# A change to a kernel

A Trainium2 kernel in Tile. Each change is traced through the code before it is run; then its result is given, and at the end why.

## The inputs

From the reference program:

~~~python
D_MODEL = 2048
BATCH = 1
SEQ = 256
DEPTH = 1
CHUNK = 64
Q_BLOCK = 128
MIX_WIDTH = D_MODEL
DIFF_HEADS = 4
DIFF_QK_DIM = 128
DIFF_V_DIM = 2 * DIFF_QK_DIM
DIFF_WIDTH = DIFF_HEADS * DIFF_V_DIM
GMLP_CHUNK = 128
GMLP_GROUPS = 8
GMLP_GROUP_DIM = 128
GMLP_WIDTH = GMLP_GROUPS * GMLP_GROUP_DIM
IN_DIM = 3 * DIFF_HEADS * 2 * DIFF_QK_DIM // 2 * 2 // 2 * 1 + 0
IN_DIM = 2 * (DIFF_HEADS * 2 * DIFF_QK_DIM) + DIFF_WIDTH + 2 * GMLP_WIDTH
NUM_BUCKETS = 32
MAX_DISTANCE = 128
FFN_HIDDEN = ((8 * D_MODEL // 3 + 255) // 256) * 256
PLE_DIM = 256
EPS = 1e-6
NEG_INF = -1e30
N_META = 16
POOL_WIDTH = D_MODEL
POOL_WINDOWS = (2, 4, 8, 16)
N_POOL_GROUPS = len(POOL_WINDOWS)
POOL_GROUP = POOL_WIDTH // N_POOL_GROUPS
CONV_WIDTH = D_MODEL
CONV_K = 3
N_BRANCHES = 2
FFN_HIDDEN_2 = ((8 * D_MODEL // 3 + 255) // 256) * 256
IN_PROJ_WIDTH = POOL_WIDTH + 3 * CONV_WIDTH + N_BRANCHES * D_MODEL
_drawn_inputs = setup_inputs
def setup_inputs(seed=0):
    out = dict(first_inputs(seed))
    for name, value in second_inputs(seed + 1).items():
        if name != "x":
            out[name + "_2"] = value
    return out
def setup_inputs(seed=0):
    import zlib
    import numpy as np
    out = dict(_drawn_inputs(seed))
    spreads = {}
    factors = {'lambda_k1': 2.957,
     'lambda_q2': 2.884,
     'gmlp_ln_b': 7.168,
     'norm_mix_g_2': 2.977,
     'b_gate_2': 8.0,
     'pool_scale_2': 30.933,
     'norm_ffn_g_2': 14.984,
     'norm_final_g_2': 7.719}
    for name, (base, spread) in spreads.items():
        noise = np.random.default_rng([zlib.crc32(name.encode()), seed]).standard_normal(out[name].shape)
        drawn = base * np.exp(spread * noise) if base else spread * noise
        out[name] = __import__('jax').numpy.asarray(drawn.astype(out[name].dtype))
    for name, factor in factors.items():
        out[name] = (out[name] * factor).astype(out[name].dtype)
    return out
~~~

## The kernel

This version passes the check below.

~~~python
import contextlib
import math
import numpy as np
import concourse.bass as bass
import concourse.tile as tile
from concourse import mybir
F32 = mybir.dt.float32
F32R = mybir.dt.float32r
I32 = mybir.dt.int32
AF = mybir.ActivationFunctionType
ALU = mybir.AluOpType
AX = mybir.AxisListType
P = 128
T = 256
D = 2048
KD = D // P
META = 16
TM = META + T
H = 4
HID = 5632
BLOCKS = (16, 16, 12)
EPS = 1e-6
NEG = -1e30
STEP = 1024
CHUNK = 2048
AHEAD = 3
RAW_BUFS = 4
COLS = {}
_n = 0
for _name, _w in (
    ("attn_g", 16), ("ffn_g", 16), ("fin_g", 16), ("mix_g2", 16), ("ffn_g2", 16),
    ("pool_s", 16), ("b_gate", 32), ("conv", 48), ("fin_g2", 16), ("subln", 2), ("lam", 4),
    ("ln_g", 8), ("ln_b", 8),
):
    COLS[_name] = (_n, _n + _w)
    _n += _w
NCOLS = _n
def plan():
    units = []
    def a(kind, w, c0, kt, k0=0, nc=256, **kw):
        units.append(dict(kind=kind, w=w, c0=c0, kt=kt, k0=k0, nc=nc, **kw))
    for j in range(2):
        a("v", "w_in", 2048 + 512 * j, 16, nc=512, j=j)
    for j in range(2):
        a("zg", "w_in", 4096 + 512 * j, 16, nc=512, j=j)
    for h in range(H):
        a("q", "w_in", 256 * h, 16, h=h)
        a("k", "w_in", 1024 + 256 * h, 16, h=h)
    for p in range(4):
        a("zu", "w_in", 3072 + 256 * p, 16, p=p)
    for p in range(8):
        a("out", "w_out", 256 * p, 16, p=p)
    t0 = 0
    for b, n in enumerate(BLOCKS):
        for p in range(n // 2):
            c = t0 * P + 256 * p
            a("w1", "ffn_w1", c, 16, p=p)
            a("w3", "ffn_w3", c, 16, p=p)
        for p in range(8):
            a("w2", "ffn_w2", 256 * p, n, k0=t0 * P, p=p, last=b == len(BLOCKS) - 1)
        t0 += n
    for p in range(8):
        a("up", "pl_w_up", 256 * p, 2, p=p)
        a("gate", "pl_w_gate", 256 * p, 16, p=p)
    for g in range(4):
        for q in range(2):
            a("u2", "w_in_2", 512 * g + 256 * q, 16, g=g, p=2 * g + q)
        for q in range(2):
            a("ga2", "w_in_2", 8192 + 512 * g + 256 * q, 16, p=2 * g + q)
        for q in range(2):
            a("pool2", "pool_w_2", 256 * q, 4, k0=512 * g, g=g, p=2 * g + q)
    for p in range(8):
        a("gc2", "w_in_2", 4096 + 256 * p, 16, p=p)
        a("v2", "w_in_2", 6144 + 256 * p, 16, p=p)
        a("gb2", "w_in_2", 2048 + 256 * p, 16, p=p)
    for p in range(8):
        a("gbr2", "w_in_2", 10240 + 256 * p, 16, p=p)
    for p in range(8):
        a("conv2", "conv_out_w_2", 256 * p, 16, p=p)
    for p in range(8):
        a("o2", "w_o_2", 256 * p, 16, p=p)
    t0 = 0
    for b, n in enumerate(BLOCKS):
        for p in range(n // 2):
            c = t0 * P + 256 * p
            a("w1b", "w_gate_up_2", c, 16, p=p)
            a("w3b", "w_gate_up_2", HID + c, 16, p=p)
        for p in range(8):
            a("w2b", "w_down_2", 256 * p, n, k0=t0 * P, p=p, last=b == len(BLOCKS) - 1)
        t0 += n
    steps = []
    for u in units:
        per = min(STEP // u["nc"], u["kt"])
        u["steps"] = u["kt"] // per
        for i in range(u["steps"]):
            steps.append(dict(u=u, i=i, kt=i * per, nk=per, size=per * u["nc"]))
    chunks = []
    for n, s in enumerate(steps):
        if n < 2 or not chunks or chunks[-1]["size"] + s["size"] > CHUNK or n == 2:
            off = chunks[-1]["off"] + P * chunks[-1]["size"] if chunks else 0
            chunks.append(dict(off=off, size=0))
        s["chunk"], s["at"] = len(chunks) - 1, chunks[-1]["size"]
        chunks[-1]["size"] += s["size"]
    return units, steps, chunks
def t5_buckets():
    rel = np.arange(-255, 128)
    n = np.abs(rel)
    edges = [8, 12, 16, 23, 32, 46, 64, 91]
    large = np.zeros_like(n) + 7
    for e in edges:
        large += n >= e
    return np.where(rel > 0, 16, 0) + np.where(n < 8, n, np.minimum(large, 15))
class Kernel:
    def __init__(self, tc, a, out):
        self.tc, self.nc, self.a, self.out = tc, tc.nc, a, out
        self.units, self.steps, self.chunks = plan()
    def col(self, name, i, n=1):
        o = COLS[name][0] + i
        return self.cols[:, o:o + n]
    def tmp(self, shape, tag, bufs=2, dt=F32):
        return self.tp.tile(shape, dt, tag=tag, name=tag, bufs=bufs)
    def misc(self):
        return self.pm.tile([P, 512], F32, tag="misc", name="misc", bufs=2)
    def rsqrt(self, m, out):
        v = self.nc.vector
        t = self.tmp([P, META], "ct", 1)[:, :m.shape[1]]
        v.tensor_scalar(t.bitcast(I32), m.bitcast(I32), 1, None, ALU.logical_shift_right)
        v.tensor_scalar(out.bitcast(I32), t.bitcast(I32), -1, 0x5F3759DF, ALU.mult, ALU.add)
        for _ in range(3):
            v.tensor_tensor(t, out, out, ALU.mult)
            v.scalar_tensor_tensor(t, t, -0.5, m, ALU.mult, ALU.mult)
            v.scalar_tensor_tensor(out, t, 1.5, out, ALU.add, ALU.mult)
    def few(self, name, n=2):
        return self.tmp([P, META], name, 2)[:, :n]
    def sums(self, parts):
        m = self.misc()
        for tt in range(2):
            for i, (x, w) in enumerate(parts):
                self.nc.tensor.matmul(m[:, 2 * tt:2 * tt + 2], x[:, tt * P:(tt + 1) * P], self.sel[:, w],
                                      start=i == 0, stop=i == len(parts) - 1)
        return m[:, 0:4].rearrange("p (t s) -> p s t", s=2)
    def root(self, m, scale):
        a, r = self.few("ca"), self.few("cr")
        self.nc.vector.tensor_scalar(a, m, scale, EPS, ALU.mult, ALU.add)
        self.rsqrt(a, r)
        return r
    def diagonal(self, r):
        d = self.tmp([P, 2, P], "dg", 2)
        for tt in range(2):
            self.nc.vector.tensor_scalar(d[:, tt], self.ident, r[:, tt:tt + 1], None, ALU.mult)
        return d
    def spread(self, d):
        m = self.misc()
        self.nc.tensor.matmul(m[:, :T].rearrange("p (a b) -> p a b", b=P), self.ones, d, start=True, stop=True)
        return m[:, :T]
    def norm_at(self, n, parts, scale, dst):
        w = {}
        def first():
            w["m"] = self.sums(parts())
        def second():
            w["r"] = self.root(w["m"][:, 0], scale)
            w["d"] = self.diagonal(w["r"])
        def third():
            self.nc.scalar.activation(dst, self.spread(w["d"]), AF.Copy)
        for i, fn in enumerate((first, second, third)):
            self.later(n + i, fn)
        return w
    def both(self, x, w=0):
        return [(x[:, 0], w), (x[:, 1], w)]
    def square_last(self):
        sq = self.tmp([P, 2, T], "sq")
        self.nc.scalar.activation(sq, self.h[7], AF.Square)
        return sq
    def bc(self, ap, n):
        return ap.unsqueeze(1).to_broadcast([P, n, ap.shape[-1]])
    def split(self, hi, lo, src):
        self.nc.scalar.activation(hi, src, AF.Copy)
        self.nc.vector.tensor_tensor(lo, src, hi.bitcast(F32), ALU.subtract)
    def split_scaled(self, hi, lo, src, g):
        self.nc.scalar.activation(hi, src, AF.Identity, scale=g)
        self.nc.vector.scalar_tensor_tensor(lo, src, g, hi.bitcast(F32), ALU.mult, ALU.subtract)
    def xs_mv(self, kt):
        return self.xs[kt // 2][:, kt % 2]
    def gs_mv(self, kt, a=META):
        return self.gs[kt // 2][:, kt % 2, :, a:]
    def gs_x(self, p):
        return self.gs[p][:, :, :, META:]
    def split_pair(self, d, src):
        self.split(d[:, :, 0], d[:, :, 1], src)
    def load(self, c):
        ch = self.chunks[c]
        t = self.wp.tile([P, CHUNK], F32, tag="raw", name="raw", bufs=RAW_BUFS)
        n = ch["size"]
        src = self.a["w"][ch["off"]:ch["off"] + P * n].rearrange("(p l) -> p l", l=n)
        self.nc.sync.dma_start(t[:, :n], src)
        self.raw[c] = t
    def split_step(self, n):
        s = self.steps[n]
        src = self.raw[s["chunk"]][:, s["at"]:s["at"] + s["size"]]
        hi = self.wp.tile([P, STEP], F32R, tag="hi", name="hi", bufs=AHEAD + 1)[:, :s["size"]]
        lo = self.wp.tile([P, STEP], F32R, tag="lo", name="lo", bufs=AHEAD + 1)[:, :s["size"]]
        self.split(hi, lo, src)
        s["hi"] = hi.rearrange("p (k c) -> p k c", c=s["u"]["nc"])
        s["lo"] = lo.rearrange("p (k c) -> p k c", c=s["u"]["nc"])
    def acc(self):
        return self.pa.tile([P, 2, 512], F32, tag="acc", name="acc", bufs=3)
    def mm(self, n):
        s = self.steps[n]
        u = s["u"]
        if s["i"] == 0:
            u["ps"] = self.acc()
        if u is self.units[-1]:
            u.setdefault("all", []).append(s)
            return
        ps, hi, lo = u["ps"], s["hi"], s["lo"]
        kind = u["kind"]
        matmul = self.nc.tensor.matmul
        for j in range(s["nk"]):
            kt = s["kt"] + j
            first, last = kt == 0, kt == u["kt"] - 1
            if kind in ("v", "zg"):
                for tt in range(2):
                    x = self.xs_mv(kt)
                    xh, xl = (x[:, i, tt * P:(tt + 1) * P] for i in range(2))
                    matmul(ps[:, tt, :], xh, hi[:, j, :], start=first, stop=False)
                    matmul(ps[:, tt, :], xh, lo[:, j, :], start=False, stop=False)
                    matmul(ps[:, tt, :], xl, hi[:, j, :], start=False, stop=last)
                continue
            for m in range(2):
                self.mm_one(u, s, j, m)
    def mm_one(self, u, s, j, m):
        kind, ps, hi, lo = u["kind"], u["ps"], s["hi"], s["lo"]
        matmul = self.nc.tensor.matmul
        kt = s["kt"] + j
        first, last = kt == 0, kt == u["kt"] - 1
        wh = hi[:, j, m * P:(m + 1) * P]
        wl = lo[:, j, m * P:(m + 1) * P]
        if kind in ("u2", "gc2", "v2"):
            a = 0 if kind == "u2" else META - 2
            x = self.gs_mv(kt, a)
            o = ps[:, m, 0:TM - a]
            matmul(o, wh, x[:, 0, :], start=first, stop=False)
            matmul(o, wh, x[:, 1, :], start=False, stop=False)
            matmul(o, wl, x[:, 0, :], start=False, stop=last)
            return
        x = self.src[kind](u, kt)
        matmul(ps[:, m, :], wh, x, start=first, stop=False)
        matmul(ps[:, m, T:], wl, x[:, 0, :], start=False, stop=last)
    def whole(self, ps, out):
        b = self.tmp([P, 2, T], "half")
        self.nc.scalar.activation(b, ps[:, :, T:], AF.Copy)
        self.nc.vector.tensor_tensor(out, ps[:, :, :T], b, ALU.add)
    def whole_r(self, ps, out, r):
        self.whole(ps, out)
        self.nc.vector.tensor_tensor(out, out, self.bc(r, 2), ALU.mult)
    def add_residual(self, ps, p):
        h = self.h[p]
        self.nc.vector.tensor_tensor(h, ps[:, :, :T], h, ALU.add)
        self.nc.vector.tensor_tensor(h, ps[:, :, T:], h, ALU.add)
    def squares(self, p, acc):
        h = self.h[p]
        if p == 0:
            self.nc.gpsimd.tensor_tensor(acc, h, h, ALU.mult)
        else:
            sq = self.tmp([P, 2, T], "sq")
            self.nc.gpsimd.tensor_tensor(sq, h, h, ALU.mult)
            self.nc.gpsimd.tensor_tensor(acc, acc, sq, ALU.add)
    def at(self, n, fn):
        self.hooks.setdefault(n, []).append(fn)
    def run(self):
        tc, nc = self.tc, self.nc
        with contextlib.ExitStack() as ctx:
            pool = lambda name, **kw: ctx.enter_context(tc.tile_pool(name=name, bufs=1, **kw))
            self.wp, self.cp, self.tp = pool("weights"), pool("const"), pool("temps")
            self.pa = pool("pacc", space=bass.MemoryType.PSUM)
            self.pm = pool("pmisc", space=bass.MemoryType.PSUM)
            ctx.enter_context(tc.manual_schedule())
            self.raw, self.hooks = {}, {}
            self.src = {}
            xs = lambda u, kt: self.xs_mv(kt)
            gs = lambda u, kt: self.gs_mv(kt)
            for k in ("q", "k", "zu", "w1", "w3", "gate", "conv2", "w1b", "w3b"):
                self.src[k] = xs
            for k in ("out", "w2", "ga2", "gb2", "gbr2", "o2", "w2b"):
                self.src[k] = gs
            self.src["up"] = lambda u, kt: self.pt[:, kt]
            self.src["pool2"] = lambda u, kt: self.xs_mv(4 * u["g"] + kt)
            self.block1 = tc.tile_pool(name="block1", bufs=1)
            self.b1 = self.block1.__enter__()
            self.prologue()
            loaded = 0
            n_steps = len(self.steps)
            for n in range(-AHEAD, n_steps):
                ahead = n + AHEAD
                if ahead < n_steps:
                    while loaded < len(self.chunks) and loaded < self.steps[ahead]["chunk"] + RAW_BUFS:
                        for fn in self.hooks.pop(("load", loaded), []):
                            fn()
                        self.load(loaded)
                        loaded += 1
                    for fn in self.hooks.pop(("split", ahead), []):
                        fn()
                    self.split_step(ahead)
                if n < 0:
                    continue
                self.n = n
                self.mm(n)
                for fn in self.hooks.pop(("mm", n), []):
                    fn()
                s = self.steps[n]
                if s["i"] == s["u"]["steps"] - 1:
                    getattr(self, "ev_" + s["u"]["kind"])(s["u"])
                for fn in self.hooks.pop(n, []):
                    fn()
            assert not self.hooks, list(self.hooks)
            self.block2.__exit__(None, None, None)
    def later(self, steps, fn):
        if steps:
            self.at(self.n + steps, fn)
        else:
            fn()
    def prologue(self):
        nc, a = self.nc, self.a
        cp, b1 = self.cp, self.b1
        self.cols = cp.tile([P, NCOLS], F32, name="cols")
        self.ones = cp.tile([P, P], F32, name="ones")
        self.xs = [cp.tile([P, 2, 2, T], F32R, name=f"xs{i}") for i in range(8)]
        self.gs = [cp.tile([P, 2, 2, TM], F32R, name=f"gs{i}") for i in range(8)]
        hs = [cp.tile([P, 4, T], F32, name=f"h{i}") for i in range(4)]
        self.h = [hs[i // 2][:, 2 * (i % 2):2 * (i % 2) + 2] for i in range(8)]
        self.r = cp.tile([P, TM], F32, name="r")
        self.r1 = cp.tile([P, T], F32, name="r1")
        self.acc1 = cp.tile([P, 2, T], F32, name="acc1")
        self.acc2 = cp.tile([P, 2, T], F32, name="acc2")
        self.gg = cp.tile([P, KD], F32, name="gg")
        self.gf2 = cp.tile([P, KD], F32, name="gf2")
        self.rtok = cp.tile([P, 2], F32, name="rtok")
        self.ident = cp.tile([P, P], F32, name="ident")
        self.sel = cp.tile([P, 4, 2], F32, name="sel")
        self.v = b1.tile([P, 2, 1024], F32, name="v")
        self.vn = b1.tile([P, 2, 1024], F32, name="vn")
        self.bias = b1.tile([P, H, T], F32, name="bias")
        self.wst = b1.tile([P, 8, P], F32, name="wst")
        self.bsb = b1.tile([P, 8, P], F32, name="bsb")
        self.rwb = b1.tile([P, 8, P], F32, name="rwb")
        self.subg = b1.tile([P, 2], F32, name="subg")
        self.nlam = b1.tile([P, 1], F32, name="nlam")
        nc.vector.memset(self.ones, 1.0)
        nc.vector.memset(self.sel, 1.0)
        nc.vector.memset(self.sel[:, 0, 1:2], 0.0)
        nc.vector.memset(self.sel[:, 1, 0:1], 0.0)
        nc.scalar.dma_start(self.cols, a["cols"])
        nc.scalar.activation(self.nlam, self.ones[:, 0:1], AF.Copy)
        x = a["x"].rearrange("p (k t) -> p k t", t=T)
        def load_x(p):
            nc.sync.dma_start(self.h[p], x[:, 2 * p:2 * p + 2])
        def prep_x(p):
            self.split_h(self.xs[p], p, self.col("attn_g", 2 * p, 2))
            self.squares(p, self.acc1)
        for p in range(8):
            self.at(("load", (p + 2) // 2 if p > 1 else p), lambda p=p: load_x(p))
            self.at(("split", p), lambda p=p: prep_x(p))
        def norm_x():
            w = self.norm_at(0, lambda: self.both(self.acc1), 1.0 / D, self.r[:, META:])
            self.later(1, lambda: nc.vector.tensor_copy(self.rtok, w["r"]))
        self.at(7, lambda: self.later(1, norm_x))
        def consts1():
            nc.scalar.dma_start(self.wst, a["wst"].rearrange("p (g i) -> p g i", i=P))
            nc.scalar.dma_start(self.bsb, a["bs"].partition_broadcast(P).rearrange("p (g i) -> p g i", i=P))
        self.at(2, lambda: nc.scalar.dma_start(self.ident, a["cst"][:, 0:P]))
        self.at(8, consts1)
        self.at(12, self.consts2)
        self.at(15, self.lam)
        self.at(16, self.bias1)
        self.at(20, self.gate_rows)
        self.at(24, self.meta)
    def consts2(self):
        nc, a = self.nc, self.a
        b1 = self.b1
        self.jm = b1.tile([P, P], F32, name="jm")
        self.oh = b1.tile([P, 384], F32, tag="at", name="oh")[:32]
        self.rb = b1.tile([32, H], F32, name="rb")
        mt = b1.tile([P, 2, T], F32, tag="o", name="mt")
        self.mt, self.msq = (mt[:, i].rearrange("p (k t) -> p k t", t=META) for i in range(2))
        nc.scalar.dma_start(self.rb, a["rel"])
        nc.scalar.dma_start(self.oh, a["onehot"])
        nc.scalar.dma_start(self.jm, a["cst"][:, P:2 * P])
        nc.scalar.dma_start(self.mt, a["meta"].rearrange("p (k t) -> p k t", t=META))
    def lam(self):
        nc, b1 = self.nc, self.b1
        pr = b1.tile([P, 2], F32, name="lam")
        nc.vector.tensor_tensor(pr, self.col("lam", 0, 2), self.col("lam", 2, 2), ALU.mult)
        m = self.misc()
        nc.tensor.matmul(m[:, 0:2], self.ones, pr, start=True, stop=True)
        e = b1.tile([P, 2], F32, name="lame")
        nc.scalar.activation(e, m[:, 0:2], AF.Exp)
        init = 0.8 - 0.6 * math.exp(-0.0)
        nc.vector.scalar_tensor_tensor(self.nlam, e[:, 1:2], init, e[:, 0:1], ALU.subtract, ALU.subtract)
        nc.vector.tensor_scalar(self.subg, self.col("subln", 0, 2), 1.0 - init, None, ALU.mult)
        nc.vector.tensor_tensor(self.gg, self.col("fin_g", 0, KD), self.col("mix_g2", 0, KD), ALU.mult)
        nc.vector.tensor_tensor(self.gf2, self.col("fin_g", 0, KD), self.col("fin_g", 0, KD), ALU.mult)
        nc.vector.tensor_copy(self.sel[:, 2:4, 1], self.gf2[:, KD - 2:])
    def bias1(self):
        nc = self.nc
        m = self.misc()
        nc.tensor.matmul(m[:H, :384], self.rb, self.oh, start=True, stop=True)
        t = self.b1.tile([P, 384], F32, tag="att", name="tb")[:H]
        nc.scalar.activation(t, m[:H, :384], AF.Copy)
        d = self.a["scratch"]
        nc.scalar.dma_start(d, t)
        mh = self.b1.tile([P, H, T], F32, tag="qk", name="mh")
        src = bass.AP(tensor=d.tensor, offset=d.offset, ap=[[1, P], [384, H], [1, T]])
        nc.scalar.dma_start(mh, src)
        def rest():
            for i in range(2):
                m = self.misc()
                mv = m.rearrange("p (h k) -> p h k", k=T)
                nc.tensor.matmul(mv, self.jm, mh[:, 2 * i:2 * i + 2], start=True, stop=True)
                nc.scalar.activation(self.bias[:, 2 * i:2 * i + 2], mv, AF.Copy)
            nc.vector.memset(self.bias[0:64, :, 192:T], NEG)
        self.later(4, rest)
    def gate_rows(self):
        self.nc.vector.memset(self.wst[64:P, :, 0:64], 0.0)
        for i in range(2):
            m = self.misc()
            mv = m.rearrange("p (g i) -> p g i", i=P)
            self.nc.tensor.matmul(mv, self.ones, self.wst[:, 4 * i:4 * i + 4], start=True, stop=True)
            for g in range(4 * i, 4 * i + 4):
                self.nc.vector.scalar_tensor_tensor(self.rwb[:, g], mv[:, g - 4 * i], self.col("ln_b", g), self.bsb[:, g],
                                                    ALU.mult, ALU.add)
    def meta(self):
        nc = self.nc
        mt, sq = self.mt, self.msq
        nc.gpsimd.tensor_tensor(sq, mt, mt, ALU.mult)
        s = self.b1.tile([P, META], F32, name="ms")
        nc.vector.tensor_reduce(s, sq.rearrange("p k t -> p t k"), AX.X, ALU.add)
        m = self.misc()
        nc.tensor.matmul(m[:, :META], self.ones, s, start=True, stop=True)
        a = self.few("ca", META)
        nc.vector.tensor_scalar(a, m[:, :META], 1.0 / D, EPS, ALU.mult, ALU.add)
        self.rsqrt(a, self.r[:, :META])
        g = self.col("mix_g2", 0, KD)
        nc.vector.tensor_tensor(sq, mt, g.unsqueeze(2).to_broadcast([P, KD, META]), ALU.mult)
        for i in range(8):
            d = self.gs[i][:, :, :, :META]
            s = sq[:, 2 * i:2 * i + 2]
            nc.gpsimd.tensor_copy(d[:, :, 0], s)
            nc.gpsimd.tensor_tensor(d[:, :, 1], s, d[:, :, 0].bitcast(F32), ALU.subtract)
    def ev_v(self, u):
        def out():
            for tt in range(2):
                self.nc.scalar.activation(self.v[:, tt, 512 * u["j"]:512 * u["j"] + 512], u["ps"][:, tt], AF.Copy,
                                          scale=self.rtok[:, tt:tt + 1])
        if u["j"] == 0:
            self.later(3, out)
        else:
            out()
    def ev_zg(self, u):
        nc, j = self.nc, u["j"]
        if j == 0:
            self.st = [self.b1.tile([P, 2, 6], F32, name=f"st{tt}") for tt in range(2)]
        for tt in range(2):
            g = self.vn[:, tt, 512 * j:512 * j + 512]
            nc.scalar.activation(g, u["ps"][:, tt], AF.Gelu_apprx_tanh, scale=self.rtok[:, tt:tt + 1])
            nc.vector.bn_stats(self.st[tt][:, j], g)
        if j == 0:
            return
        mv = self.b1.tile([P, 2, 2], F32, name="mv")
        for tt in range(2):
            nc.vector.bn_aggr(mv[:, tt], self.st[tt].rearrange("p a b -> p (a b)"))
        r = self.root(mv[:, :, 1], 1.0)
        for tt in range(2):
            t = self.vn[:, tt]
            nc.vector.tensor_scalar(t, t, mv[:, tt, 0:1], r[:, tt:tt + 1], ALU.subtract, ALU.mult)
    def whole_pool(self, ps, out):
        self.whole(ps, out)
        self.nc.gpsimd.tensor_tensor(out, out, self.bc(self.r[:, META:], 2), ALU.mult)
    def ev_q(self, u):
        self.qk = self.b1.tile([P, 4, T], F32, tag="qk", name="qk")
        self.whole_pool(u["ps"], self.qk[:, 0:2])
    def ev_k(self, u):
        qk, h = self.qk, u["h"]
        self.whole_pool(u["ps"], qk[:, 2:4])
        self.attention(qk, h)
    def attention(self, qk, h):
        nc = self.nc
        v, s, t = nc.vector, nc.scalar, nc.tensor
        b1 = self.b1
        q, k = qk[:, 0:2], qk[:, 2:4]
        parts = ((0, P), (P, 384))
        w = {}
        def scores():
            s0 = self.misc()[:, :2 * P].rearrange("p (m k) -> p m k", k=P)
            s1 = self.misc().rearrange("p (m k) -> p m k", k=T)
            for m in range(2):
                t.matmul(s0[:, m], q[:, m, :P], k[:, m, :P], start=True, stop=True)
            for m in range(2):
                t.matmul(s1[:, m], q[:, m, P:], k[:, m], start=True, stop=True)
            w["s"] = s0, s1
        def softmax():
            lg = w["lg"] = b1.tile([P, 2, 384], F32, tag="lg", name="lg")
            mx, sm = (b1.tile([P, 4], F32, tag=g, name=g) for g in ("mx", "sm"))
            w["sm"] = sm
            b = self.bias[:, h]
            for i, (a, e) in enumerate(parts):
                v.scalar_tensor_tensor(lg[:, :, a:e], w["s"][i], P ** -0.5, self.bc(b[:, P:] if i == 0 else b, 2),
                                       ALU.mult, ALU.add)
                v.tensor_reduce(mx[:, 2 * i:2 * i + 2], lg[:, :, a:e], AX.X, ALU.max)
            v.tensor_scalar(mx, mx, -1.0, None, ALU.mult)
            for i, (a, e) in enumerate(parts):
                for m in range(2):
                    c = slice(2 * i + m, 2 * i + m + 1)
                    s.activation(lg[:, m, a:e], lg[:, m, a:e], AF.Exp, bias=mx[:, c], accum_out=sm[:, c])
        def mix():
            lg, sm = w["lg"], w["sm"]
            v.reciprocal(sm, sm)
            at = w["at"] = b1.tile([P, 384], F32, tag="at", name="at")
            for i, (a, e) in enumerate(parts):
                s0, s1 = (sm[:, 2 * i + m:2 * i + m + 1] for m in range(2))
                v.tensor_scalar(s1, s1, self.nlam, None, ALU.mult)
                v.tensor_scalar(at[:, a:e], lg[:, 0, a:e], s0, None, ALU.mult)
                v.scalar_tensor_tensor(at[:, a:e], lg[:, 1, a:e], s1, at[:, a:e], ALU.mult, ALU.add)
        def turn():
            m = w["t"] = self.misc()
            for i in range(3):
                t.transpose(m[:, i * P:(i + 1) * P], w["at"][:, i * P:(i + 1) * P], self.ident)
        def turned():
            w["att"] = b1.tile([P, 384], F32, tag="att", name="att")
            s.activation(w["att"], w["t"][:, :384], AF.Copy)
        def values():
            m = w["v"] = self.misc().rearrange("p (e t) -> p e t", t=T)
            for e in range(2):
                c = slice(256 * h + P * e, 256 * h + P * (e + 1))
                t.matmul(m[:, e], self.v[:, 0, c], w["att"][:, :T], start=True, stop=False)
                t.matmul(m[:, e, P:], self.v[:, 1, c], w["att"][:, T:], start=False, stop=True)
        def squares():
            w["o"] = b1.tile([P, 2, T], F32, tag="o", name="o")
            w["sq"] = self.tmp([P, 2, T], "sq")
            s.activation(w["sq"], w["v"], AF.Square)
            for e in range(2):
                s.activation(w["o"][:, e], w["v"][:, e], AF.Identity, scale=self.subg[:, e:e + 1])
            w["r"] = b1.tile([P, T], F32, tag="ro", name="ro")
            self.norm_at(2, lambda: self.both(w["sq"]), 0.5 / P, w["r"])
        def scale():
            nc.gpsimd.tensor_tensor(w["o"], w["o"], self.bc(w["r"], 2), ALU.mult)
        def part():
            self.split_pair(self.gs_x(h), w["o"])
        for n, fn in ((2, scores), (3, softmax), (4, mix), (6, turn), (7, turned), (8, values), (9, squares),
                      (14, scale), (16, part)):
            self.later(n, fn)
    def ev_zu(self, u):
        nc, p = self.nc, u["p"]
        v = nc.vector
        m = self.misc().rearrange("p (g t) -> p g t", t=T)
        for g in range(2):
            for tt in range(2):
                gg = 2 * p + g
                nc.tensor.matmul(m[:, g, tt * P:(tt + 1) * P], self.vn[:, tt, gg * P:(gg + 1) * P], self.wst[:, gg],
                                 start=True, stop=True)
        z = self.tmp([P, 2, T], "e1")
        self.whole_r(u["ps"], z, self.r[:, META:])
        nc.scalar.activation(z, z, AF.Gelu_apprx_tanh)
        def gate():
            st = self.tmp([P, 2, T], "e2")
            for g in range(2):
                gg = 2 * p + g
                v.scalar_tensor_tensor(st[:, g].rearrange("p (n i) -> p n i", i=P),
                                       m[:, g].rearrange("p (n i) -> p n i", i=P), self.col("ln_g", gg),
                                       self.bc(self.rwb[:, gg], 2), ALU.mult, ALU.add)
            v.tensor_tensor(z, z, st, ALU.mult)
            self.split_pair(self.gs_x(4 + p), z)
        self.later(1, gate)
    def ev_out(self, u):
        p = u["p"]
        self.opened(u, "ffn_g")
        if p == 7:
            self.block1.__exit__(None, None, None)
            self.block2 = self.tc.tile_pool(name="block2", bufs=1)
            self.b2 = self.block2.__enter__()
            self.pt = self.b2.tile([P, 2, 2, T], F32R, name="pt")
            self.ga = self.b2.tile([P, KD, T], F32, name="ga")
            self.gb = self.b2.tile([P, KD, T], F32, name="gb")
            self.later(20, self.load_p)
    def opened(self, u, g):
        p = u["p"]
        self.add_residual(u["ps"], p)
        if p == 7:
            sq = self.square_last()
            self.norm_at(1, lambda: self.both(self.acc1) + self.both(sq), 1.0 / D, self.r1)
        else:
            self.squares(p, self.acc1)
        self.split_h(self.xs[p], p, self.col(g, 2 * p, 2))
    def split_h(self, d, p, g):
        for k in range(2):
            self.split_scaled(d[:, k, 0], d[:, k, 1], self.h[p][:, k], g[:, k:k + 1])
    def load_p(self):
        pf = self.b2.tile([P, 2, TM], F32, tag="u", name="pf", bufs=2)[:, :, :T]
        self.nc.scalar.dma_start(pf, self.a["p"].rearrange("p (k t) -> p k t", t=T))
        self.later(8, lambda: self.split_pair(self.pt, pf))
    def ev_w1(self, u):
        t = self.tmp([P, 2, T], "e1")
        self.whole_r(u["ps"], t, self.r1)
        self.sl = self.tmp([P, 2, T], "e2")
        self.nc.scalar.activation(self.sl, t, AF.Silu)
    def ev_w3(self, u):
        nc, sl = self.nc, self.sl
        nc.gpsimd.tensor_tensor(sl, sl, self.bc(self.r1, 2), ALU.mult)
        t = self.tmp([P, 2, T], "e1")
        self.whole(u["ps"], t)
        nc.vector.tensor_tensor(t, t, sl, ALU.mult)
        self.split_pair(self.gs_x(u["p"]), t)
    def ev_w2(self, u):
        p = u["p"]
        self.add_residual(u["ps"], p)
        if u["last"]:
            self.split_pair(self.xs[p], self.h[p])
    def ev_up(self, u):
        self.upt = self.b2.tile([P, 2, TM], F32, tag=f"w{u['p'] % 2}", name="up")[:, :, :T]
        self.whole(u["ps"], self.upt)
    def ev_gate(self, u):
        nc, p = self.nc, u["p"]
        h = self.h[p]
        t = self.tmp([P, 2, T], "e1")
        self.whole(u["ps"], t)
        nc.scalar.activation(t, t, AF.Sigmoid)
        nc.vector.tensor_tensor(t, t, self.upt, ALU.mult)
        nc.vector.tensor_tensor(h, h, t, ALU.add)
        if p == 7:
            self.norms2(self.square_last())
        self.split_h(self.gs_x(p), p, self.gg[:, 2 * p:2 * p + 2])
        if p == 7:
            return
        sq = self.acc1 if p == 0 else self.tmp([P, 2, T], "sq")
        nc.gpsimd.tensor_tensor(sq, h, h, ALU.mult)
        if p:
            nc.gpsimd.tensor_tensor(self.acc1, self.acc1, sq, ALU.add)
        def weigh():
            for k in range(2):
                c = self.gf2[:, 2 * p + k:2 * p + k + 1]
                if p == 0:
                    nc.vector.tensor_scalar(self.acc2[:, k], sq[:, k], c, None, ALU.mult)
                else:
                    nc.vector.scalar_tensor_tensor(self.acc2[:, k], sq[:, k], c, self.acc2[:, k], ALU.mult, ALU.add)
        if p:
            self.later(2, weigh)
        else:
            weigh()
    def norms2(self, sq):
        v, w = self.nc.vector, {}
        def first():
            w["m"] = self.sums(self.both(self.acc1, 0) + self.both(self.acc2, 1) + [(sq[:, 0], 2), (sq[:, 1], 3)])
        def second():
            a, r = self.few("ca", 4), self.few("cr", 4)
            v.tensor_scalar(a[:, 0:2], w["m"][:, 0], 1.0 / D, EPS, ALU.mult, ALU.add)
            v.tensor_scalar(a[:, 2:4], a[:, 0:2], EPS, None, ALU.mult)
            v.scalar_tensor_tensor(a[:, 2:4], w["m"][:, 1], 1.0 / D, a[:, 2:4], ALU.mult, ALU.add)
            self.rsqrt(a, r)
            w["d"] = [self.diagonal(r[:, 2 * i:2 * i + 2]) for i in (1, 0)]
        def third():
            for d, r in zip(w["d"], (self.r[:, META:], self.r1)):
                self.nc.scalar.activation(r, self.spread(d), AF.Copy)
        for i, fn in enumerate((first, second, third)):
            self.later(2 + i, fn)
        def residual(p):
            for k in range(2):
                h = self.h[p][:, k]
                v.scalar_tensor_tensor(h, h, self.col("fin_g", 2 * p + k), self.r1, ALU.mult, ALU.mult)
        for p in range(8):
            self.later(6 + 3 * p, lambda p=p: residual(p))
    def ev_u2(self, u):
        self.later(2 if u["p"] == 0 else 0, lambda: self.pool_sums(u))
    def pool_sums(self, u):
        nc, p, g = self.nc, u["p"], u["g"]
        s = self.b2.tile([P, 2, TM], F32, tag="u", name="u", bufs=2)
        nc.vector.tensor_tensor(s, u["ps"][:, :, :TM], self.bc(self.r, 2), ALU.mult)
        cur, lo = s, 0
        for i in range(g + 1):
            d = 1 << i
            lo += d
            new = self.b2.tile([P, 2, TM], F32, tag=f"w{i % 2}", name=f"w{i % 2}", bufs=1)
            a = META if i == g else lo
            nc.gpsimd.tensor_tensor(new[:, :, a:], cur[:, :, a:], cur[:, :, a - d:TM - d], ALU.add)
            cur = new
        def finish():
            t = self.tmp([P, 2, T], "e1")
            nc.vector.scalar_tensor_tensor(t, cur[:, :, META:], 1.0 / (1 << (g + 1)), s[:, :, META:],
                                           ALU.mult, ALU.subtract)
            self.split_pair(self.xs[p], t)
        self.later(3, finish)
    def gates(self, u, dst, c0):
        p = u["p"]
        t = self.tmp([P, 2, T], "e1")
        self.whole_r(u["ps"], t, self.r[:, META:])
        for k in range(2):
            self.nc.scalar.activation(dst[:, 2 * p + k], t[:, k], AF.Sigmoid, bias=self.col("b_gate", c0 + 2 * p + k))
    def ev_ga2(self, u):
        self.gates(u, self.ga, 0)
    def ev_gbr2(self, u):
        self.gates(u, self.gb, KD)
    def ev_pool2(self, u):
        p = u["p"]
        t = self.tmp([P, 2, T], "e1")
        self.whole(u["ps"], t)
        for k in range(2):
            g = self.ga[:, 2 * p + k]
            self.nc.vector.scalar_tensor_tensor(g, t[:, k], self.col("pool_s", 2 * p + k), g, ALU.mult, ALU.mult)
    def ev_gc2(self, u):
        self.gc = self.b2.tile([P, 2, TM], F32, tag="u", name="gc", bufs=2)[:, :, META - 2:]
        self.nc.vector.tensor_tensor(self.gc, u["ps"][:, :, :T + 2], self.bc(self.r[:, META - 2:], 2), ALU.mult)
    def ev_v2(self, u):
        nc, p, c = self.nc, u["p"], self.gc
        nc.gpsimd.tensor_tensor(c, c, self.bc(self.r[:, META - 2:], 2), ALU.mult)
        nc.vector.tensor_tensor(c, u["ps"][:, :, :T + 2], c, ALU.mult)
        y = self.y = self.tmp([P, 2, T], "e2")
        for k in range(2):
            w = [self.col("conv", 16 * i + 2 * p + k) for i in range(3)]
            nc.scalar.activation(y[:, k], c[:, k, 0:T], AF.Identity, scale=w[0])
            for i in (1, 2):
                nc.vector.scalar_tensor_tensor(y[:, k], c[:, k, i:i + T], w[i], y[:, k], ALU.mult, ALU.add)
        nc.gpsimd.tensor_tensor(y, y, self.bc(self.r[:, META:], 2), ALU.mult)
    def ev_gb2(self, u):
        t = self.tmp([P, 2, T], "e1")
        self.whole(u["ps"], t)
        self.nc.vector.tensor_tensor(t, t, self.y, ALU.mult)
        self.split_pair(self.xs[u["p"]], t)
    def ev_conv2(self, u):
        p, v = u["p"], self.nc.vector
        t = self.tmp([P, 2, T], "e1")
        self.whole(u["ps"], t)
        v.tensor_tensor(t, t, self.gb[:, 2 * p:2 * p + 2], ALU.mult)
        v.tensor_tensor(t, t, self.ga[:, 2 * p:2 * p + 2], ALU.add)
        self.split_pair(self.gs_x(p), t)
    def ev_o2(self, u):
        self.opened(u, "ffn_g2")
    ev_w1b, ev_w3b = ev_w1, ev_w3
    def ev_w2b(self, u):
        p = u["p"]
        if u is self.units[-1]:
            self.finish(u)
            return
        self.add_residual(u["ps"], p)
        if not u["last"]:
            return
        self.squares(p, self.acc1)
        if p < 7:
            self.later(2, lambda: self.scale_out(p))
    def finish(self, u):
        nc, p = self.nc, u["p"]
        h, ps = self.h[p], u["ps"]
        m = self.misc()[:, :T]
        m = [self.misc()[:, :2] for _ in range(2)]
        def total(x, **kw):
            for tt in range(2):
                nc.tensor.matmul(m[tt], x[:, tt * P:(tt + 1) * P], self.sel[:, 0], **kw)
        sq = []
        for k in range(2):
            for s in u["all"]:
                for j in range(s["nk"]):
                    self.mm_one(u, s, j, k)
            if k == 0:
                total(self.acc1[:, 0], start=True, stop=False)
                total(self.acc1[:, 1], start=False, stop=False)
            nc.vector.tensor_tensor(h[:, k], ps[:, k, :T], h[:, k], ALU.add)
            nc.vector.tensor_tensor(h[:, k], ps[:, k, T:], h[:, k], ALU.add)
            sq.append(self.tmp([P, 2, T], "sq")[:, 0])
            nc.scalar.activation(sq[k], h[:, k], AF.Square)
        for k in range(2):
            total(sq[k], start=False, stop=k == 1)
        a, r = self.few("ca"), self.few("cr")
        for tt in range(2):
            nc.vector.tensor_scalar(a[:, tt:tt + 1], m[tt][:, 0:1], 1.0 / D, EPS, ALU.mult, ALU.add)
        self.rsqrt(a, r)
        self.scale_out(p)
        m = self.spread(self.diagonal(r))
        out = self.out.rearrange("p (k t) -> p k t", t=T)
        for p in range(8):
            h = self.h[p]
            nc.vector.tensor_tensor(h, h, self.bc(m, 2), ALU.mult)
            (nc.sync if p % 2 else nc.scalar).dma_start(out[:, 2 * p:2 * p + 2], h)
    def scale_out(self, p):
        for k in range(2):
            h = self.h[p][:, k]
            self.nc.scalar.activation(h, h, AF.Identity, scale=self.col("fin_g2", 2 * p + k))
def feature_major(x):
    t, f = x.shape
    return np.ascontiguousarray(x.T.reshape(f // P, P, t).transpose(1, 0, 2)).reshape(P, -1)
def columns(*vectors):
    return np.concatenate([v.reshape(-1, P).T for v in vectors], axis=1)
def kernel(**inputs):
    import concourse.bacc as bacc
    from concourse.bass_utils import run_bass_kernel_spmd
    i = {n: np.asarray(v) for n, v in inputs.items()}
    flat = {n: i[n].reshape(-1, i[n].shape[-1]) for n in i}
    _, steps, _ = plan()
    chunks = {}
    for s in steps:
        u, k0 = s["u"], (s["u"]["k0"] + s["kt"] * P)
        w = flat[u["w"]][k0:k0 + s["nk"] * P, u["c0"]:u["c0"] + u["nc"]]
        w = w.reshape(s["nk"], P, u["nc"]).transpose(1, 0, 2).reshape(P, -1)
        chunks.setdefault(s["chunk"], []).append(w)
    w = np.concatenate([np.concatenate(chunks[c], axis=1).ravel() for c in sorted(chunks)])
    eye = np.eye(P, dtype=np.float32)
    onehot = np.zeros((32, 384), np.float32)
    buckets = t5_buckets()
    onehot[buckets, np.arange(len(buckets))] = 1.0
    arrays = {
        "w": w,
        "cols": columns(*(i[n] for n in (
            "attn_norm_g", "ffn_norm_g", "final_norm_g", "norm_mix_g_2", "norm_ffn_g_2", "pool_scale_2", "b_gate_2",
            "conv_w_2", "norm_final_g_2", "subln_g", "lambda_q1", "lambda_q2", "lambda_k1", "lambda_k2",
            "gmlp_ln_g", "gmlp_ln_b"))),
        "x": feature_major(i["x"][0]),
        "p": feature_major(i["p"][0, 0]),
        "meta": feature_major(i["meta_tokens_2"]),
        "wst": np.ascontiguousarray(i["gmlp_ws"][0].transpose(2, 0, 1)).reshape(P, -1),
        "bs": i["gmlp_b"].reshape(-1),
        "cst": np.concatenate([eye, eye[::-1]], axis=1),
        "onehot": onehot,
        "rel": i["rel_bias"],
    }
    nc = bacc.Bacc("TRN2", target_bir_lowering=False, num_devices=1, dynamic_dma_scratch_size=1024)
    args, feed = {}, {}
    for n, v in arrays.items():
        feed["in_" + n] = np.ascontiguousarray(v)
        args[n] = nc.dram_tensor("in_" + n, v.shape, mybir.dt.from_np(v.dtype), kind="ExternalInput").ap()
    out = nc.dram_tensor("out", (P, KD * T), F32, kind="ExternalOutput").ap()
    with tile.TileContext(nc) as tc:
        with tc.tile_pool(name="dram", bufs=1, space=bass.MemoryType.DRAM) as dp:
            args["scratch"] = dp.tile([H, 384], F32, name="scratch")
            Kernel(tc, args, out).run()
    r = run_bass_kernel_spmd(nc, [feed], core_ids=[0])
    o = r.results[0]["out"].reshape(P, KD, T).transpose(2, 1, 0)
    return np.ascontiguousarray(o).reshape(1, T, D)
~~~

## The check

Each version is built for the chip and then run in the instruction-level simulator with its race detector on. The run must end, and the outputs must be finite and agree with the reference within bounds. A version can fail by a data race, a semaphore race, a deadlock, NaN or inf, wrong values, a read of memory that it has not written, or a refusal by the build. The simulator fills memory that was never written with NaN and refuses most reads of bytes that still belong to an earlier tile. Tile gives a tile its slot at its first write; tiles of one tag take their slots in the order in which the code first writes them, while other ready work may be reordered; a deadlock over slots is found when the kernel is built.

## Change 1, to the kernel above

~~~diff
--- before.py
+++ after.py
@@ -153,7 +153,7 @@
         m = self.misc()
         self.nc.tensor.matmul(m[:, :T].rearrange("p (a b) -> p a b", b=P), self.ones, d, start=True, stop=True)
         return m[:, :T]
-    def norm_at(self, n, parts, scale, dst):
+    def norm_at(self, steps, parts, scale, dst):
         w = {}
         def first():
             w["m"] = self.sums(parts())
@@ -161,9 +161,11 @@
             w["r"] = self.root(w["m"][:, 0], scale)
             w["d"] = self.diagonal(w["r"])
         def third():
-            self.nc.scalar.activation(dst, self.spread(w["d"]), AF.Copy)
-        for i, fn in enumerate((first, second, third)):
-            self.later(n + i, fn)
+            w["s"] = self.spread(w["d"])
+        def fourth():
+            self.nc.scalar.activation(dst, w["s"], AF.Copy)
+        for n, fn in zip(steps, (first, second, third, fourth)):
+            self.later(n, fn)
         return w
     def both(self, x, w=0):
         return [(x[:, 0], w), (x[:, 1], w)]
@@ -361,7 +363,7 @@
             self.at(("load", (p + 2) // 2 if p > 1 else p), lambda p=p: load_x(p))
             self.at(("split", p), lambda p=p: prep_x(p))
         def norm_x():
-            w = self.norm_at(0, lambda: self.both(self.acc1), 1.0 / D, self.r[:, META:])
+            w = self.norm_at((0, 1, 2, 3), lambda: self.both(self.acc1), 1.0 / D, self.r[:, META:])
             self.later(1, lambda: nc.vector.tensor_copy(self.rtok, w["r"]))
         self.at(7, lambda: self.later(1, norm_x))
         def consts1():
@@ -500,13 +502,15 @@
         def softmax():
             lg = w["lg"] = b1.tile([P, 2, 384], F32, tag="lg", name="lg")
             mx, sm = (b1.tile([P, 4], F32, tag=g, name=g) for g in ("mx", "sm"))
-            w["sm"] = sm
+            w["mx"], w["sm"] = mx, sm
             b = self.bias[:, h]
             for i, (a, e) in enumerate(parts):
                 v.scalar_tensor_tensor(lg[:, :, a:e], w["s"][i], P ** -0.5, self.bc(b[:, P:] if i == 0 else b, 2),
                                        ALU.mult, ALU.add)
                 v.tensor_reduce(mx[:, 2 * i:2 * i + 2], lg[:, :, a:e], AX.X, ALU.max)
             v.tensor_scalar(mx, mx, -1.0, None, ALU.mult)
+        def exps():
+            lg, mx, sm = w["lg"], w["mx"], w["sm"]
             for i, (a, e) in enumerate(parts):
                 for m in range(2):
                     c = slice(2 * i + m, 2 * i + m + 1)
@@ -540,13 +544,14 @@
             for e in range(2):
                 s.activation(w["o"][:, e], w["v"][:, e], AF.Identity, scale=self.subg[:, e:e + 1])
             w["r"] = b1.tile([P, T], F32, tag="ro", name="ro")
-            self.norm_at(2, lambda: self.both(w["sq"]), 0.5 / P, w["r"])
+            self.norm_at((3, 5, 6, 7) if h < H - 1 else (2, 3, 4, 5), lambda: self.both(w["sq"]), 0.5 / P, w["r"])
         def scale():
             nc.gpsimd.tensor_tensor(w["o"], w["o"], self.bc(w["r"], 2), ALU.mult)
         def part():
             self.split_pair(self.gs_x(h), w["o"])
-        for n, fn in ((2, scores), (3, softmax), (4, mix), (6, turn), (7, turned), (8, values), (9, squares),
-                      (14, scale), (16, part)):
+        end = 2 if h < H - 1 else 0
+        for n, fn in ((2, scores), (3, softmax), (4, exps), (5, mix), (6, turn), (7, turned), (8, values),
+                      (9, squares), (14 + end, scale), (16 + end, part)):
             self.later(n, fn)
     def ev_zu(self, u):
         nc, p = self.nc, u["p"]
@@ -586,7 +591,7 @@
         self.add_residual(u["ps"], p)
         if p == 7:
             sq = self.square_last()
-            self.norm_at(1, lambda: self.both(self.acc1) + self.both(sq), 1.0 / D, self.r1)
+            self.norm_at((1, 2, 3, 3), lambda: self.both(self.acc1) + self.both(sq), 1.0 / D, self.r1)
         else:
             self.squares(p, self.acc1)
         self.split_h(self.xs[p], p, self.col(g, 2 * p, 2))
~~~

### Trace

1. The diff, hunk by hunk.
 - `norm_at` takes a tuple of steps. The old `third` becomes `third` (spread matmul into a `misc` PSUM tile, kept as `w["s"]`) and `fourth` (ScalarE copy into `dst`).
 - `norm_x` passes `(0, 1, 2, 3)`; destination `self.r[:, META:]`.
 - `softmax` keeps `w["mx"]`; the Exp loop becomes `exps`.
 - `squares` passes `(3, 5, 6, 7)` for h < 3 and `(2, 3, 4, 5)` for h = 3; destination `w["r"]`, tag `ro`.
 - The attention table: exps at 4, mix at 5, scale at `14 + end`, part at `16 + end`, with `end` = 2 for h < 3 and 0 for h = 3.
 - `opened` passes `(1, 2, 3, 3)`; destination `self.r1`.

2. Timetable of steps. Units `v` and `zg` have nc=512, so `per` is 2 and each unit takes 8 steps: four units cover 0..31. Units with nc=256 and kt=16 take 4 steps. `q` of head 0 covers 32..35 and `k` covers 36..39, so `ev_k` runs at B = 39, 47, 55, 63 for h = 0..3. `ev_zu` runs at 67, 71, 75, 79.

3. `norm_x`. The hook `self.at(7, lambda: self.later(1, norm_x))` runs it at 8. `first` is immediate, `second` is at 9, `third` at 10, `fourth` at 11. The `rtok` copy is registered for 9 after `second`, so `w["r"]` exists by then. `ev_v` with j=0 (n=7) reads `rtok` at 10. The first reader of `self.r[:, META:]` is `whole_pool` in `ev_q` at 35, well after 11. The spread tile lives from 10 to 11 and `lam` takes its `misc` tile at 15. This hunk closes.

4. `softmax` and `exps`. `mx` is negated on VectorE at B+3 under the name stored in `w["mx"]`. `exps` at B+4 reads `lg` and `mx`, and writes `sm`. `mix` at B+5 reads `sm` and `lg`, after `exps`. `turn` at B+6 reads `w["at"]`, written at B+5. The tags `lg`, `mx` and `sm` are next claimed at B+11, after `mix`. Names and order agree.

5. `opened` at p = 7 with `(1, 2, 3, 3)`. `later(3, third)` is registered before `later(3, fourth)`, so in one hook list `third` runs first and `w["s"]` exists. `self.r1` is written at the same step as before, 111+3. It closes.

6. Does the attention norm still deliver `w["r"]` before `scale` uses it? `squares` runs at B+9 and only then calls `self.norm_at((3, 5, 6, 7) ...)`. With `self.n` = B+9 this gives `first` at B+12, `second` at B+14, `third` at B+15 and `fourth` at B+16. `scale` is registered by `self.later(n, fn)` with n = `14 + end` = 16, from `ev_k` at `self.n` = B, so its key is B+16. The two share a key. For h = 0 both are at 55.

7. Order inside the shared key. `at` does `self.hooks.setdefault(n, []).append(fn)` and the main loop runs `for fn in self.hooks.pop(n, []): fn()`, so order is order of registration. For key 55: at n=39 `scale` of head 0 is appended; at n=47 `values` of head 1 (47+8) is appended; at n=48 `fourth` of head 0 (48+7) is appended. The list is [scale, values, fourth]. `scale` therefore issues `nc.gpsimd.tensor_tensor(w["o"], w["o"], self.bc(w["r"], 2), ALU.mult)` before `self.nc.scalar.activation(dst, w["s"], AF.Copy)` exists in the program.

8. Is there another writer of `w["r"]`? The tile is made in `squares` by `w["r"] = b1.tile([P, T], F32, tag="ro", name="ro")`, and no other line writes it; it is a fresh tile per head. Before the change the writer was the old `third` at 9+2+2 = 13 and `scale` was at 14, one step later. After the change the only write follows the read in code order. A dependency tracker that follows code order sees a read without a producer, then a later write that must wait for that read. The multiply cannot be repaired by scheduling.

9. The last head as a check. For h = 3, B = 63 and `squares` runs at 72; `(2, 3, 4, 5)` gives `fourth` at 77. `end` is 0, so `scale` is at 63+14 = 77, registered at 63. The collision and the wrong order repeat, so all four heads read `ro` too early. The middle trips, h = 1 and h = 2, have shared keys 63 and 71 in the same order.

10. Could the `misc` slots (two) stop the build first? For head 0: `first` at 51 takes a tile after softmax of head 1 (50) read both score tiles. At 53 `turn` takes the second slot, then `second` reads the first. At 54 `turned` reads, then `third` takes a slot. At 55 `values` takes the other, then `fourth` reads. No third live tile appears here. At 71 the spread tile of head 2 (from 70), the `ev_zu` tile (read by `gate` at 72) and the `values` tile of head 3 meet. `values` must wait for `fourth` of head 2, which comes later in the list. That copy is a ScalarE instruction whose only PSUM input was produced at 70, so it does not depend on the waiting matmul and the queue can drain. A slot cycle there is possible only if the scheduler holds ScalarE back behind the code order; the printed code does not show that. It comes later than key 55 anyway.

11. How the early read shows. For head 0 the tag `ro` has never been written, and a tile gets its slot only at its first write, so the read names bytes that hold nothing valid. For heads 1 to 3 the slot still carries the previous head's values. A read of unwritten or foreign bytes is therefore met before any NaN travels on into `gs_x(h)` and the outputs. Whether the builder instead refuses the slotless read or stalls over it is not in the printed lines.

12. Forecast. The certain fault, on every schedule, is `scale` reading `w["r"]` ahead of `fourth` at key 55, since both fall on B+16 and `scale` was registered first. The slot crowding at 71 ranks behind it as merely possible. The version is expected to fail by reading memory that was never written.

Verdict before the run: it reads memory that it has not written, or goes out of bounds (chance of passing: 3 in 100).

### Result

The version deadlocked.

~~~text
DeadlockException: Deadlock detected!
Tile o_1568 (needed by I-1571, InstActivation from kernel.py::545) is waiting for a slot of tag 'o' (without tag= or offset=, a tile's tag is its name) of pool 'block1' (bufs=1); all of that tag's slots are held by o_1319.
Tile misc_1599 (needed by I-1602, InstMatmult from kernel.py::500) is waiting for a slot of tag 'misc' (without tag= or offset=, a tile's tag is its name) of pool 'pmisc' (bufs=2); all of that tag's slots are held by misc_1541, misc_1598.
Tile raw_1632 (needed by I-1633, InstDMACopy from kernel.py::197) is waiting for a slot of tag 'raw' (without tag= or offset=, a tile's tag is its name) of pool 'weights' (bufs=4); all of that tag's slots are held by raw_1381, raw_1446, raw_1514, raw_1574.
If the tiles on a line above must be live at the same time, raise bufs= for their tag or give some of them another tag.
  line 832, in kernel: with tile.TileContext(nc) as tc:
~~~

## Trying a fix

Line 545 is the Identity write of `w["o"]` in `squares`. `o_1568` needs the only `o` slot, held by `o_1319` of the head before. With `end = 2`, `part`, the last reader of `o`, runs at B+18, but the next head's `squares` runs at B+17, so the new write waits for a read behind it in code. Line 500 writes `s1`: `misc_1598` is its `s0`, and `misc_1541` is likely the values tile that the blocked line 545 must read. The `raw` wait at line 197 likely follows from that stall. Step 6's equal key for `scale` and `fourth` is a second fault. With one `o` slot, a repair must order `fourth`, `scale`, `part` before B+17. The shorter norm table also frees the spread tile before `values` at 71, unlike moving `scale` and `part` alone.

~~~diff
--- before.py
+++ after.py
@@ -545,12 +545,11 @@
                 s.activation(w["o"][:, e], w["v"][:, e], AF.Identity, scale=self.subg[:, e:e + 1])
             w["r"] = b1.tile([P, T], F32, tag="ro", name="ro")
-            self.norm_at((3, 5, 6, 7) if h < H - 1 else (2, 3, 4, 5), lambda: self.both(w["sq"]), 0.5 / P, w["r"])
+            self.norm_at((2, 3, 4, 5), lambda: self.both(w["sq"]), 0.5 / P, w["r"])
         def scale():
             nc.gpsimd.tensor_tensor(w["o"], w["o"], self.bc(w["r"], 2), ALU.mult)
         def part():
             self.split_pair(self.gs_x(h), w["o"])
-        end = 2 if h < H - 1 else 0
         for n, fn in ((2, scores), (3, softmax), (4, exps), (5, mix), (6, turn), (7, turned), (8, values),
-                      (9, squares), (14 + end, scale), (16 + end, part)):
+                      (9, squares), (15, scale), (16, part)):
             self.later(n, fn)
     def ev_zu(self, u):
~~~

For every head `fourth` is at B+14, `scale` at B+15 and `part` at B+16, before the next claim of `o` at B+17. The spread tile shares the two `misc` slots with `turn` at B+14 and is read in that step. For head 2, `ev_zu` at 67 joins the sums tile and at 68 the spread tile, never a third. For head 3 the same holds at 75 and 76. `part` at 79 precedes the `out` products, so the remaining risk is small. Chance of passing: 93 in 100.

The patched version passed the check.

The pass confirms the new timetable as a whole; the patched version was not run on a chip. It cures the `o` fault and puts `fourth` before `scale`. "Before B+17" was stricter than needed: what counts is order in code, and `part` at key B+17 would still run ahead of the next head's `squares`, because it is registered one head earlier. No run tested the shorter norm table alone, nor showed the `ro` order failing by itself. The four norm stages and `exps` stay; heads 0 to 2 give up the extra step between `first` and `second` and two steps of room before `part`.

## Why change 1 failed

The message shows the first write of `o_1568` waiting for the slot that `o_1319` holds; a tile gives up its slot only after its last use. In `part` that last use is the VectorE subtraction in `split`, which needs `hi` from the ScalarE copy before it. That copy also reads `o`, and it stands later in code than the blocked ScalarE write, so under `tc.manual_schedule()` it likely stays behind it. Before the change, `part` at B+16 came one step ahead of the next head's `squares` at B+17, so one slot sufficed.

On a chip. The build stops while the instructions are being ordered, so no program exists and nothing reaches a chip.

The trace in hindsight. No step visited tag `o`. Step 4 checked `lg`, `mx` and `sm`, but not the tile whose life `(14 + end, scale), (16 + end, part)` lengthens. It also put the next claim of `sm` at B+11, whereas `sm` is first written in `exps`, at B+12 for the next head; its conclusion stands, as that too is after `mix`. Setting `part` beside the next head's `squares` at B+8+9, with `tag="o"` in a pool opened with `bufs=1`, would have shown the fault.

Step 7's order is right: `scale` stood before `fourth` at key 55. Steps 11 and 12 went too far in saying how that would show; the message never names `ro`, and no run shows that fault's own outcome. The patched version does not have it: `fourth` is at B+14 and `scale` at B+15. Step 10 examined `misc` as a cause, whereas in this message it is likely a consequence of the stalled `o` write.

To carry over. When a change delays the last reader of a tile in a software-pipelined loop, compare that step with the next trip's first write of the same tag and count the slots, for every tag the delayed functions read. Where the two are hooks under one key, the order of registration decides.
